# A change to a kernel

A Trainium2 kernel in raw Bass. Each change is traced through the code before it is run; then its result is given, and at the end why.

## The inputs

From the reference program:

~~~python
D_MODEL = 1024
BATCH = 1
SEQ = 256
DEPTH = 2
N_META = 16
BLOCK = 128
PAD = BLOCK - N_META
ROPE_THETA = 10000.0
NORM_EPS = 1e-6
MASK_VALUE = -1e30
MLA_HEADS = 8
MLA_Q_LORA = 256
MLA_KV_LORA = 128
MLA_NOPE = 64
MLA_ROPE = 32
MLA_V = 64
MLA_QK = MLA_NOPE + MLA_ROPE
SB_HEADS = 8
SB_HEAD_DIM = 64
DIFF_HEADS = 4
DIFF_HEAD_DIM = 64
DIFF_V_DIM = 2 * DIFF_HEAD_DIM
N_BRANCHES = 3
MLA_OUT = MLA_HEADS * MLA_V
SB_OUT = SB_HEADS * SB_HEAD_DIM
DIFF_QK = DIFF_HEADS * 2 * DIFF_HEAD_DIM
DIFF_OUT = DIFF_HEADS * DIFF_V_DIM
BRANCH_WIDTH = MLA_OUT + SB_OUT + DIFF_OUT
D_FF = 4 * D_MODEL
IN_SIZES = (MLA_Q_LORA, MLA_KV_LORA, MLA_ROPE,
            SB_OUT, SB_OUT, SB_OUT,
            DIFF_QK, DIFF_QK, DIFF_OUT,
            N_BRANCHES * D_MODEL)
IN_COLS = sum(IN_SIZES)
GRID_W = 64
CTX_LEN = 256
N_MIXERS = 4
MIX_RET, MIX_NAT, MIX_POOL, MIX_SWA = 0, 1, 2, 3
N_RET = len(range(MIX_RET, DEPTH, N_MIXERS))
N_NAT = len(range(MIX_NAT, DEPTH, N_MIXERS))
def setup_inputs(seed=0):
    out = dict(first_inputs(seed))
    for name, value in second_inputs(seed + 1).items():
        if name != "x":
            out[name + "_2"] = value
    return out
def setup_inputs(seed=0):
    import zlib
    import numpy as np
    out = dict(_drawn_inputs(seed))
    spreads = {}
    factors = {'ln1_g': 2.728,
     'mla_cq_norm_g': 8.0,
     'mla_ckv_norm_g': 8.0,
     'mla_q_norm_g': 8.0,
     'mla_k_norm_g': 8.0,
     'diff_q_norm_g': 5.307,
     'diff_k_norm_g': 5.942,
     'diff_lambda': 3.595,
     'diff_out_norm_g': 5.27,
     'gate_b': 8.0,
     'b_mod_2': 8.0,
     'norm_g_2': 8.0,
     'ret_gn_g_2': 8.0,
     'nat_rpb_2': 64.0,
     'final_norm_g_2': 8.575}
    for name, (base, spread) in spreads.items():
        noise = np.random.default_rng([zlib.crc32(name.encode()), seed]).standard_normal(out[name].shape)
        drawn = base * np.exp(spread * noise) if base else spread * noise
        out[name] = jnp.asarray(drawn.astype(out[name].dtype))
    for name, factor in factors.items():
        out[name] = (out[name] * factor).astype(out[name].dtype)
    return out
~~~

## The kernel

This version passes the check below. Parts that the changes do not touch are left out, as marked.

~~~python
from contextlib import ExitStack, contextmanager
import math
import numpy as np
import concourse.bass as bass
from concourse import mybir
F32 = mybir.dt.float32
F32R = mybir.dt.float32r
ACT = mybir.ActivationFunctionType
ALU = mybir.AluOpType
AX = mybir.AxisListType.X
P = 128
D = 1024
NC = D // P
NX, NM, NCTX = 256, 16, 256
T1 = NX + NM
T2 = NX + NCTX
DEPTH = 2
FF1 = 4096 // P
FF2 = 2816 // P
MH, MQK, MNOPE, MROPE, MV = 8, 96, 64, 32, 64
# ... lines 21 to 23 left out
NH, GW = 16, 64
KW = 16
EPS = 1e-6
MASK = -1e30
PW = 1024
# ... lines 29 to 34 stand in the diff
C_SBM = C_MSK + 432
C_MC = C_SBM + 384 + T1
C_MS = C_MC + T1
C_DC = C_MS + T1
# ... lines 39 to 47 left out
P_C = DEPTH * PL
P_BMOD = P_C
P_NG = P_BMOD + DEPTH * MODT
P_GN = P_NG + DEPTH * 3 * NC
# ... lines 52 to 55 left out
FIRST, LEAD = 3, 2
# ... lines 57 to 59 left out
assert UNIT_FILLS + len(SPREAD_FILL) == 16
# ... lines 61 to 71 left out
PT = 3 * 432
UR = 32
SUM_W, DK = 64, 64
# ... lines 75 to 92 left out
class Lane:
# ... lines 94 to 99 left out
    def take(self, sem, n=1, lag=0):
        c = self.count(sem)
        c.add(n)
        if c.reg is not None or c.static > lag:
            self.eng.wait_ge(sem, c.value(lag))
    def settle(self, sem):
        c = self.count(sem)
        if c.reg is not None or c.static:
            self.eng.wait_ge(sem, c.value())
    @contextmanager
    def loop(self, trips, counts):
# ... lines 111 to 117 left out
        for c, per in counts:
            assert c.static - c.entry == per, (c.static, c.entry, per)
            c.reg, c.per = None, 0
            c.static = c.entry + per * trips
def build_program(nc, t):
    ctx = ExitStack()
    with ctx:
        base = 16512
        place = [base]
        def sb(name, floats, dt=F32, at=None):
            if at is None:
                at = place[0]
                place[0] += 32 * -(-floats // 8)
            return nc.alloc_sbuf_tensor_at(name, [P, floats], dt, offset=at)
        def sem(name):
# ... lines 133 to 139 stand in the diff
        whi = sb("whi", RAW * PW, F32R)
        modraw, modprod = sb("modraw", 2 * MOD_W), sb("modprod", MOD_W)
        sq = sb("sq", 2 * T2)
        tmp = sb("tmp", 2 * T2)
        rs = sb("rs", T2)
# ... lines 145 to 157 stand in the diff
            return nc.alloc_sbuf_tensor_at(name, [P, floats], dt, offset=arena0 + 4 * at)
        qm, km = ar("qm", 0, 8 * T1), ar("km", 8 * T1, 8 * T1)
        o = 16 * T1
        sbq, sbk, dfq, dfk = (ar(n, o + 4 * T1 * i, 4 * T1) for i, n in enumerate(("sbq", "sbk", "dfq", "dfk")))
        o += 16 * T1
        vm, vs, vd = (ar(n, o + 1536 * i, 1536) for i, n in enumerate(("vm", "vs", "vd")))
        o += 3 * 1536
        outs1 = o
        ohi, olo = ar("ohi", o, 12 * T1, F32R), ar("olo", o + 12 * T1, 12 * T1, F32R)
        o += 24 * T1
        wuq, wukv = ar("wuq", outs1, 2 * 768), ar("wukv", outs1 + 1536, 1024)
        cqkv = ar("cqkv", outs1 + 2560, 3 * T1)
        krope = ar("krope", outs1 + 2560 + 3 * T1, T1)
        dout, dsq = ar("dout", 16 * T1, 4 * T1), ar("dsq", 20 * T1, 4 * T1)
        att = ar("att", o, 2624)
        stick_z0, stick_z1 = ar("stick_z0", outs1 + 8 * T1, 4 * T1), ar("stick_z1", outs1 + 20 * T1, 4 * T1)
        stick_z = ((stick_z0, 0, stick_z0, 768), (stick_z1, 0, stick_z1, 384), (att, 1952, att, 2336), (stick_z0, 384, stick_z1, 656))
        stick_l = (0, 1296)
        cb = ar("cb", AW - 2 * D, 2 * D)
# ... lines 177 to 188 stand in the diff
        dec = ar("dec", 19072, 4 * 256)
        prb = ar("prb", 20096, 6 * 256)
        gated = ar("gated", 20096 + 6 * 256, 512)
        rlo = ar("rlo", 0, 16 * T2, F32R)
        rhi = ar("rhi", 8192, 16 * T2, F32R)
        qn, kn = ar("qn", 0, 8 * NX), ar("kn", 2048, 8 * T2)
        vn = ar("vn", 6144, 4 * D)
        nhi, nlo = ar("nhi", 10240, 8 * NX, F32R), ar("nlo", 12288, 8 * NX, F32R)
        bia = ar("bia", 14336, 4 * 384 + 256)
        nsc = ar("nsc", 19072, 6 * 512)
        npt = ar("npt", 19072 + 6 * 512, 2 * 512)
        def gate_at(i):
            return (gates, i * T1) if i < 16 else (gates_h, (i - 16) * T1) if i < 23 else (gates_l, 0)
        ps = ctx.enter_context(nc.psum_tensor("ps", [P, 8 * 512], F32))
        def bank(b, lo=0, hi=512, p0=0, p1=P):
            return ps[p0:p1, b * 512 + lo:b * 512 + hi]
# ... lines 205 to 217 left out
        part_d, part_hi, part_lo = (sem(n) for n in ("hidden_ready", "hidden_hi_ready", "hidden_lo_ready"))
# ... lines 219 to 276 left out
        def _(pool):
            pool.memset(eps[:, :], EPS).then_inc(eps_set, 1)
            pool.memset(steady[:, :], 1.0).then_inc(eps_set, 1)
# ... lines 280 to 290 left out
            pool.wait_ge(rs_ready, 2 * DEPTH + 5)
# ... lines 292 to 298 left out
            for hh in range(NH):
# ... lines 300 to 307 left out
                if hh == 3:
                    pool.wait_ge(nlo_ready, (2 * DEPTH + 5) * NC)
# ... lines 310 to 313 left out
        def _(pe):
            lane = Lane(pe)
            ones, ident = con[:, C_ONES:C_ONES + P], con[:, C_ID:C_ID + P]
            def three(out, w_hi, w_lo, x_hi, x_lo, start, stop):
                pe.matmul(out, w_hi, x_hi, start=start, stop=False)
                pe.matmul(out, w_hi, x_lo, start=False, stop=False)
                return pe.matmul(out, w_lo, x_hi, start=False, stop=stop)
# ... lines 321 to 332 left out
            def first_tiles(T, w, count=FIRST, middle=None):
                banks = [new_bank() for _ in range(count)]
                pans = [panel() for _ in range(count)]
                def walk(k, js):
# ... lines 337 to 339 left out
                    for j in js:
                        wh, wl = pans[j]
# ... lines 342 to 355 left out
            def tiles(n, x_hi, x_lo, T, w, first=0, middle=None):
                if first:
                    first_tiles(T, w, first, middle)
                    n -= first
                def one():
                    b = new_bank()
                    wh, wl = panel()
                    for k in range(NC):
                        last = three(bank(b, 0, T), wh(k), wl(k), x_hi[:, k * w:k * w + T], x_lo[:, k * w:k * w + T], k == 0, k == NC - 1)
                    last.then_inc(panel_done, 1)
                trips, rest = divmod(n, 4)
                if trips:
                    with lane.loop(trips, [(lane.panel, 4), (lane.tile, 4)]):
                        for _ in range(4):
                            one()
                for _ in range(rest):
                    one()
            def feature(T):
                b = new_bank()
                wh, wl = panel()
# ... lines 376 to 378 left out
            def token_quarter(banks, q, tok, w):
                wh, wl = panel()
                for kk in range(2):
                    k = 2 * q + kk
                    for b, (c0, n) in zip(banks, tok):
                        xh, xl = xhi[:, k * w + c0:k * w + c0 + n], xlo[:, k * w + c0:k * w + c0 + n]
                        out = bank(b, 0, 512, 0, n)
                        pe.matmul(out, xh, wh(4 * kk, 512), start=(k == 0), stop=False)
                        pe.matmul(out, xl, wh(4 * kk, 512), start=False, stop=False)
                        last = pe.matmul(out, xh, wl(4 * kk, 512), start=False, stop=(k == NC - 1))
                last.then_inc(panel_done, 1)
            def token_tiles(groups, tok, w):
                for _ in range(groups):
                    banks = [new_bank() for _ in tok]
                    for q in range(4):
                        token_quarter(banks, q, tok, w)
# ... lines 395 to 411 left out
            def stats_last(T):
                sums_last(T)
                stay_busy(4, 7, 0)
                for i, c0 in enumerate(NORM_TILES[T]):
                    lane.take(diag_ready)
                    pe.matmul(bank(5 if c0 < 2 * P else 7, c0, c0 + P), ones, sq[:, i * P:(i + 1) * P], start=True, stop=True).then_inc(rs_spread, 1)
# ... lines 418 to 425 left out
            def residual_tiles(K, x_hi, x_lo, T, w, norm=None, ready=None):
                norm = T if norm is None else norm
                u = 0
                if K == NC:
                    pair = [(new_bank(), panel()) for _ in range(2)]
                    for k0, k1 in ((0, K - 2), (K - 2, K)):
                        for b, (wh, wl) in pair:
                            for k in range(k0, k1):
                                if b == pair[0][0] and k in (0, K - 2, K - 1):
                                    lane.take(ready, 1 if k else K - 2)
                                last = three(bank(b, 0, T), wh(k), wl(k), x_hi[:, k * w:k * w + T], x_lo[:, k * w:k * w + T], k == 0, k == K - 1)
                            if k1 == K:
                                last.then_inc(panel_done, 1)
                for m in range(2 if K == NC else 0, NC):
                    b = new_bank()
                    for k in range(K):
                        if m == 0 and ready is not None and (k == 0 or k >= K - 4):
                            lane.take(ready, 1 if k else K - 4)
                        if u == 0:
                            wh, wl = panel()
                        last = three(bank(b, 0, T), wh(u), wl(u), x_hi[:, k * w:k * w + T], x_lo[:, k * w:k * w + T], k == 0, k == K - 1)
                        u = (u + 1) % 8
                        if u == 0:
                            last.then_inc(panel_done, 1)
                        elif k == K - 1:
                            last.then_inc(tile_done, 1)
                if norm:
                    stats_first(norm)
                    stay_busy(12 if norm > T else 3 if norm == T2 else 5, 7, 0)
                    stats_last(norm)
# ... lines 456 to 485 left out
            def units():
# ... lines 487 to 509 left out
                pe.matmul(bank(7, 0, 2), con[0:64, C_ONES:C_ONES + P], sm[0:64, 40:42], start=True, stop=True).then_inc(lam_ps, 1)
# ... lines 511 to 554 left out
            for layer in range(DEPTH):
# ... lines 556 to 592 left out
                def latent_values(c):
                    b = new_bank()
                    for rows, v0, lo, hi, pt in ((16, 1024, 0, 272, 384), (P, 0, 0, 256, 0), (P, 512, 128, 256, 256)):
                        for j in range(2):
                            v, w_ = v0 + (2 * c + j) * MV, PT + j * 656 + pt
# ... lines 598 to 623 left out
                for hh in range(SH):
# ... lines 625 to 642 left out
                    if hh % 2:
                        lane.take(stick_ready, 2)
                        b, pair = new_bank(), (stick_bufs(hh - 1)[0], z)
                        for i in range(3):
                            for j in range(2):
                                p0, v0, w_ = 64 * j, (hh - 1 + j) * 64, pair[j]
# ... lines 649 to 670 left out
                def branch(mp, br):
                    wh, wl = panel()
                    for j in range(2):
                        b = new_bank()
                        for k in range(4):
                            c = (br * 4 + k) * T1
                            last = three(bank(b, 0, T), wh(4 * j + k), wl(4 * j + k), ohi[:, c:c + T], olo[:, c:c + T], k == 0, k == 3)
# ... lines 678 to 690 left out
                    branch(mp, br)
                residual_tiles(NC, mhi, mlo, T, T1, norm=0, ready=part_lo)
                tiles(FF1, xhi, xlo, T, T1, first=LEAD, middle=lambda: fold_sums(T))
# ... lines 694 to 709 stand in the diff
                            q = (r * 4 + kk) * T2
                            k = (r * 4 + 2 + kk) * T2
                            last = pe.matmul(bank(4 + i // 2, (i % 2) * 256, (i % 2) * 256 + 256), qk2[:, k + kt * P:k + (kt + 1) * P],
                                             qk2[:, q + q0:q + q0 + NX], start=(kk == 0), stop=(kk == 1))
                    last.then_inc(r_s, 1)
                def gate_panel():
# ... lines 716 to 727 stand in the diff
                    lane.take(r_p)
                    lane.take(r_vc)
                    for c in range(4):
# ... lines 731 to 743 left out
                    pe.matmul(bank(7), ones, sq[:, 0:T2], start=True, stop=True).then_inc(r_var, 1)
                    for _ in range(3):
                        gate_panel()
# ... lines 747 to 757 stand in the diff
                    for j in range(2):
                        p0 = 64 * j
                        pe.matmul(bank(4 + g % 2 * 2 + j), qn[p0:p0 + 64, c * NX + tt * P:c * NX + (tt + 1) * P], kn[p0:p0 + 64, c * T2:(c + 1) * T2], start=True, stop=True).then_inc(n_s, 1)
                def nat_values(g):
# ... lines 762 to 765 left out
                    for i in range(4):
                        for j in range(2):
                            v = i * D + (2 * c + j) * 64
                            last = pe.matmul(bank(N_OUT + c % 2, tt * P, (tt + 1) * P, 64 * j, 64 * j + 64), vn[:, v:v + 64], npt[:, j * 512 + i * P:j * 512 + (i + 1) * P], start=(i == 0), stop=(i == 3))
# ... lines 770 to 776 stand in the diff
                        nat_scores(1)
                wait_tiles(lane)
                assert lane.tile.slot(BANKS) in (N_TR, N_TR + 1)
                pe.wait_ge(n_mx, 2)
# ... lines 781 to 796 left out
                residual_tiles(8, nhi, nlo, NX, NX, ready=n_lo)
# ... lines 798 to 800 left out
        def _(act):
            lane = Lane(act)
            def split():
                if lane.split.reg is None and lane.split.static >= n_panels:
# ... lines 805 to 807 left out
                act.activation(whi[:, s * PW:(s + 1) * PW], raw[:, s * PW:(s + 1) * PW], ACT.Copy).then_inc(hi_split, 1)
# ... lines 809 to 815 left out
            def panels(n, body=None, extra=(), tiles_each=1, first=0):
                trips, rest = divmod(n, 4)
                if trips:
                    with lane.loop(trips, [(lane.panel, 4), (lane.split, 4), (lane.tile, 4 * tiles_each)] + [(lane.count(s), 4 * k) for s, k in extra]) as i:
                        for j in range(4):
                            next_panel()
                            if body:
                                body(i * 4 + (first + j))
                            lane.tile.add(tiles_each)
                for j in range(rest):
                    next_panel()
                    if body:
                        body(first + trips * 4 + j)
                    lane.tile.add(tiles_each)
            def col(tens, i, w, n):
                return tens[:, i * w:i * w + n] if isinstance(i, int) else tens[:, bass.ds(i * w, n)]
            def evacuated():
                act.wait_ge(bank_free[lane.tile.slot(BANKS)], lane.tile.round(BANKS) + 1)
            def squares(m, T):
                if m >= 3:
                    lane.take(acc_ready)
                act.activation(sq[:, (m % 2) * T2:(m % 2) * T2 + T] if m else tmp[:, 0:T], h[:, m * T2:m * T2 + T], ACT.Square).then_inc(sq_ready, 1)
            def squares_part(m, c0):
# ... lines 839 to 841 left out
                act.activation(sq[:, s:s + NX], h[:, m * T2 + c0:m * T2 + c0 + NX], ACT.Square).then_inc(sq_ready, 1)
            def root(T):
                lane.count(acc_ready).add()
                for b, i0, n in NORM_PARTS[T]:
                    lane.take(stat_done)
                    act.activation(sm[:, 48 + i0:48 + i0 + n], bank(b, i0 * SUM_W, (i0 + n) * SUM_W).rearrange("p (n x) -> p n x", x=SUM_W)[:, :, 0], ACT.Sqrt, bias=eps[:, 0:1], scale=1.0 / D).then_inc(root_done, 1)
            def norm(T, shifts=None, then=None, between=None):
# ... lines 849 to 855 stand in the diff
                    if shifts is None:
                        lane.take(nx_ready)
                        act.activation(xhi[:, c * w:c * w + T], tmp[:, (c % 2) * T2:(c % 2) * T2 + T], ACT.Copy).then_inc(nhi_ready, 1)
                    else:
                        segs = shifts(c)
                        for c0, n, sh in segs:
                            lane.take(nx_ready)
                            last = act.activation(xhi[:, c * w + c0:c * w + c0 + n], tmp[:, (c % 2) * T2 + c0:(c % 2) * T2 + c0 + n], ACT.Identity, bias=sh)
                        last.then_inc(nhi_ready, 1)
            def residual(K, T, norm_=None, gain=None):
                norm_ = T if norm_ is None else norm_
                for m, (ends, inside) in enumerate(residual_tiles_of(K)):
                    if m == NC - 1 and norm_ and gain is None:
# ... lines 869 to 880 left out
                    elif norm_:
                        evacuated()
                        if gain is not None:
                            act.activation(xhi[:, m * T1:m * T1 + T], h[:, m * T2:m * T2 + T], ACT.Identity, scale=par[:, gain + m:gain + m + 1]).then_inc(nhi_ready, 1)
                        squares(m, norm_)
                    lane.tile.add()
                if gain is not None:
# ... lines 888 to 903 left out
            for layer in range(DEPTH):
# ... lines 905 to 911 left out
                first = lane.tile.static
                panels(3)
                for i in range(3):
                    wait_tile(lane, first + i)
                act.activation(sq[:, 0:3 * T1], cqkv[:, :], ACT.Square).then_inc(low_sq, 1)
# ... lines 917 to 922 left out
                act.activation(rs[0:2, 0:T1], bank(4, 0, T1, 0, 2), ACT.Sqrt, bias=eps[0:2, 0:1], scale=con[0:2, C_RS2:C_RS2 + 1]).then_inc(low_rs, 1)
# ... lines 924 to 926 left out
                for i in range(2 * MH + 3):
                    lane.take(up_done)
                    b = lane.tile.slot(BANKS)
                    if i % 2 == 0:
                        if i < MH:
                            act.activation(qm[0:MQK, i * T1:(i + 1) * T1], bank(b, 0, T1, 0, MQK), ACT.Copy).then_inc(bank_free[b], 1)
                        elif i < 2 * MH:
                            j = i - MH
                            act.activation(km[0:MNOPE, j * T1:(j + 1) * T1], bank(b, 0, T1, 0, MNOPE), ACT.Copy).then_inc(bank_free[b], 1)
                        else:
                            j = i - 2 * MH
                            n = QT[j][1]
                            act.activation(vm[0:n, j * 512:(j + 1) * 512], bank(b, 0, 512, 0, n), ACT.Copy).then_inc(bank_free[b], 1)
# ... lines 940 to 944 left out
                def filler(n):
# ... lines 946 to 951 left out
                    if n < 8:
                        b = lane.tile.slot(BANKS)
                        dst = (sbq, sbk)[n // 4]
                        act.activation(dst[:, (n % 4) * T1:(n % 4 + 1) * T1], bank(b, 0, T1), ACT.Copy, scale=(0.125, 1.0)[n // 4]).then_inc(bank_free[b], 1)
                        lane.tile.add()
                    else:
                        for j, (c0, m) in enumerate(QT):
                            b = lane.tile.slot(BANKS)
                            act.activation((vs, vd)[n // 4 - 2][0:m, j * 512:(j + 1) * 512], bank(b, 0, 512, 0, m), ACT.Copy).then_inc(bank_free[b], 1)
# ... lines 961 to 967 left out
                for u in range(-1, len(src)):
                    if u + 1 < len(src):
# ... lines 970 to 974 left out
                        act.activation(sq[p0:p1, a * T1:(a + 1) * T1], tens[p0:p1, i * T1:(i + 1) * T1], ACT.Square).then_inc(u_sq, 1)
# ... lines 976 to 986 left out
                act.activation(sm[:, 42:44], bank(7, 0, 2), ACT.Exp).then_inc(lam_e, 1)
                if layer == 0:
                    act.activation(sm[:, DK:DK + 8], par[:, P_DEC:P_DEC + 2 * RH], ACT.Abs).then_inc(astep, 1)
                    lane.take(astep)
                    act.activation(sm[:, DK + 8:DK + 16], sm[:, DK:DK + 8], ACT.Exp, scale=-1.0).then_inc(dk_e, 1)
# ... lines 992 to 1008 left out
                def pair_hi(c):
                    b = lane.tile.slot(BANKS)
                    act.activation(ohi[:, c * T1:(c + 1) * T1], bank(b, 0, T1), ACT.Copy).then_inc(ohi_ready, 1)
# ... lines 1012 to 1014 left out
                for hh in range(MH):
# ... lines 1016 to 1021 left out
                    act.activation(att[:, pt:pt + 384], bank(6, 0, 384), ACT.Copy).then_inc(ptc_ready, 1)
# ... lines 1023 to 1026 left out
                def softplus(hh):
                    zs, ls = stick_bufs(hh)
                    lane.take(z_ready)
                    for v, w_ in zip(zs, ls):
                        act.activation(w_, v, ACT.Abs).then_inc(astep, 1)
                    lane.take(astep, 2)
                    for w_ in ls:
                        act.activation(w_, w_, ACT.Exp, scale=-1.0).then_inc(astep, 1)
# ... lines 1035 to 1064 left out
                for hh in range(DH):
# ... lines 1066 to 1068 left out
                    act.activation(att[:, 1728:1728 + 384], bank(6, 0, 384), ACT.Copy).then_inc(ptc_ready, 1)
                    act.activation(att[0:16, 1728 + 384:1728 + 656], bank(7, 0, 272, 0, 16), ACT.Copy).then_inc(ptm_ready, 1)
# ... lines 1071 to 1075 left out
                    act.activation(dout[:, hh * T1:(hh + 1) * T1], bank(b, 0, T1), ACT.Copy).then_inc(bank_free[b], 1)
                    lane.tile.add()
                lane.take(do_ps)
                act.activation(rs[0:DH, 0:T1], bank(4, 0, T1, 0, DH), ACT.Sqrt, bias=eps[0:DH, 0:1], scale=1.0 / P).then_inc(do_rs, 1)
# ... lines 1080 to 1090 left out
                for hh in range(DH):
                    lane.take(do_out)
                    c = 8 + hh
                    act.activation(ohi[:, c * T1:(c + 1) * T1], dout[:, hh * T1:(hh + 1) * T1], ACT.Copy).then_inc(ohi_ready, 1)
                for mp, br in BRANCH_ORDER:
# ... lines 1096 to 1101 left out
                    for j in range(2):
                        m = 2 * mp + j
                        lane.take(part_d)
                        act.activation(mhi[:, m * T1:m * T1 + T], mrg[:, (mp % 2 * 2 + j) * T1:(mp % 2 * 2 + j) * T1 + T], ACT.Copy).then_inc(part_hi, 1)
# ... lines 1106 to 1111 left out
                def hidden_hi(i):
                    b = lane.tile.slot(BANKS, -1)
                    lane.take(part_d)
                    act.activation(col(fhi, i, T1, T), sq[:, (b % 2) * T2:(b % 2) * T2 + T], ACT.Copy).then_inc(part_hi, 1)
                def squared(i, lag=2):
                    b = lane.tile.slot(BANKS)
                    act.wait_ge(bank_free[b], lane.tile.round(BANKS) + 1)
                    lane.take(part_lo, lag=lag)
                    act.activation(sq[:, (b % 2) * T2:(b % 2) * T2 + T], tmp[:, (b % 2) * T2:(b % 2) * T2 + T], ACT.Square).then_inc(part_d, 1)
# ... lines 1121 to 1127 left out
                for at, n in ((0, FF1),):
                    panels(1, first_hidden, extra=((part_lo, 1),), first=at)
                    panels(n - 1, next_hidden, extra=((part_d, 1), (part_lo, 1)), first=at + 1)
                    hidden_hi(at + n - 1)
                if layer == DEPTH - 1:
                    act.wait_ge(ctx_in, 16)
                residual(FF1, T, T1 if layer < DEPTH - 1 else T2)
                if layer + 1 < DEPTH:
                    load_up(layer + 1)
            def shifts(layer, j, T):
                def of(c):
                    at = layer * 2 * MODT + ((j * 3) * NC + c) * 2
                    return [(s * NX, NX, modv[:, at + s:at + s + 1]) for s in range(T // NX)]
                return of
            def swiglu(layer, j, T):
                norm(T, shifts(layer, j, T), then=ACT.Silu)
                def pair(i):
                    next_panel()
                    b = lane.tile.slot(BANKS)
                    act.activation(tmp[:, (b // 2) * T2:(b // 2) * T2 + T], bank(b, 0, T), ACT.Silu).then_inc(bank_free[b], 1)
                    lane.tile.add()
# ... lines 1149 to 1155 stand in the diff
                residual(FF2, T)
            def block2():
                lane.take(mod2_ready)
                swiglu(0, 0, T2)
                act.dma_start(rtab[:, :], t["rtab"]).then_inc(rtab_in, 16)
                lane.take(mod2_ready)
                norm(T2, shifts(0, 1, T2))
                def qk_copy(i0):
                    def body(i):
                        b = lane.tile.slot(BANKS)
                        hd, c = divmod(i, 2)
                        act.activation(qk2[:, (hd * 4 + i0 + c) * T2:(hd * 4 + i0 + c + 1) * T2], bank(b), ACT.Copy, scale=1.0 if i0 == 0 else RQK ** -0.5).then_inc(bank_free[b], 1)
# ... lines 1168 to 1173 left out
                def decay(r):
                    lane.take(r_arg)
                    act.activation(dec[:, 0:512], dec[:, 0:512], ACT.Exp)
                    act.activation(dec[:, 512:1024], rtab[:, R_F:R_F + 512], ACT.Exp, scale=sm[:, DK + 32 + r:DK + 33 + r])
                    act.activation(tmp[:, 0:512], rtab[:, R_G:R_G + 512], ACT.Exp, scale=sm[:, DK + 36 + r:DK + 37 + r]).then_inc(r_e, 1)
                for g in range(4):
                    for _ in range(3):
                        next_panel()
                    def evacuate():
                        for tt in range(4):
                            b = lane.tile.slot(BANKS)
                            if tt % 2 == 0:
                                dst = v2[:, g * 2048 + tt * 512:g * 2048 + (tt + 1) * 512]
                                if g == 1:
                                    act.activation(dst, bank(4 + tt), ACT.Copy).then_inc(wide_free, 1)
                                else:
                                    act.activation(dst, bank(b), ACT.Copy).then_inc(bank_free[b], 1)
# ... lines 1191 to 1200 left out
                def gated_hi(i):
                    lane.take(part_d)
                    act.activation(rhi[:, i * T2:(i + 1) * T2], gated[:, :], ACT.Copy).then_inc(part_hi, 1)
                for r in range(RH):
                    if r + 1 < RH:
                        decay(r + 1)
                    for c in range(4):
# ... lines 1208 to 1212 left out
                        act.activation(sq[:, s:s + T2], bank(b), ACT.Square).then_inc(r_sq, 1)
                        act.activation(qk2[:, (r * 4 + c) * T2:(r * 4 + c + 1) * T2], bank(b), ACT.Copy).then_inc(bank_free[b], 1)
# ... lines 1215 to 1217 left out
                    act.activation(rs[:, :], bank(7), ACT.Sqrt, bias=eps[:, 0:1], scale=1.0 / RV).then_inc(r_rs, 1)
# ... lines 1219 to 1236 left out
                def q_copy(i):
                    b = lane.tile.slot(BANKS)
                    act.activation(col(qn, i, NX, NX), bank(b, 0, NX), ACT.Copy, scale=64 ** -0.5).then_inc(bank_free[b], 1)
                panels(8, q_copy)
                def k_copy(i):
                    b = lane.tile.slot(BANKS)
                    act.activation(col(kn, i, T2, T2), bank(b), ACT.Copy).then_inc(bank_free[b], 1)
# ... lines 1244 to 1246 left out
                def evacuate_wide():
                    for tt in (0, 2):
                        act.activation(vn[:, tt * D:tt * D + 512], bank(4 + tt), ACT.Copy).then_inc(wide_free, 1)
                next_panel(evacuate_wide)
                def evacuate():
                    for tt in range(4):
                        b = lane.tile.slot(BANKS)
                        if tt % 2 == 0:
                            act.activation(vn[:, tt * D + 512:(tt + 1) * D], bank(b), ACT.Copy).then_inc(bank_free[b], 1)
                        lane.tile.add()
                def nat_exp(g):
                    for j in range(2):
# ... lines 1259 to 1261 left out
                        act.activation(v, v, ACT.Exp, bias=sm[:, a:a + 1], scale=-1.0, accum_out=sm[:, 6 + a:7 + a]).then_inc(n_e, 1)
                def nat_hi(c):
                    act.wait_ge(n_o, 2 * c + 2)
                    act.activation(nhi[:, c * NX:(c + 1) * NX], bank(N_OUT + c % 2, 0, 256), ACT.Copy).then_inc(n_hi, 1)
# ... lines 1266 to 1270 left out
                for g in range(NH):
# ... lines 1272 to 1275 left out
                    for j in range(2):
                        act.wait_ge(n_t, 2 * g + j + 1)
                        act.activation(npt[:, j * 512:(j + 1) * 512], bank(N_TR + j), ACT.Copy).then_inc(n_pt, 1)
# ... lines 1279 to 1287 left out
        def _(dve):
# ... lines 1289 to 1292 left out
            def split():
# ... lines 1294 to 1298 left out
                dve.tensor_tensor(wlo[:, s * PW:(s + 1) * PW], raw[:, s * PW:(s + 1) * PW], whi[:, s * PW:(s + 1) * PW].bitcast(F32), ALU.subtract).then_inc(lo_split, 1)
# ... lines 1300 to 1318 left out
            def col(tens, i, w, n):
                return tens[:, i * w:i * w + n] if isinstance(i, int) else tens[:, bass.ds(i * w, n)]
            def own(b):
                dve.wait_ge(bank_free[b], lane.tile.round(BANKS) + 1)
            def inverse_roots(T):
                for b, i0, n in NORM_PARTS[T]:
                    lane.count(stat_done).add()
                    lane.take(root_done)
                    dve.reciprocal(sm[:, 52 + i0:52 + i0 + n], sm[:, 48 + i0:48 + i0 + n]).then_inc(dstep if i0 + n < len(NORM_TILES[T]) else rs_ready, 1)
                    lane.take(dstep if i0 + n < len(NORM_TILES[T]) else rs_ready)
                    for i in range(i0, i0 + n):
                        dve.tensor_scalar(sq[:, i * P:(i + 1) * P], con[:, C_ID:C_ID + P], sm[:, 52 + i:53 + i], None, ALU.mult).then_inc(diag_ready, 1)
            def fold_roots(T):
# ... lines 1332 to 1334 left out
                dve.reciprocal(sm[:, 52:52 + n], sm[:, 48:48 + n]).then_inc(rs_ready, 1)
                lane.take(rs_ready)
                for i in range(n):
                    dve.tensor_scalar(rs[:, i * P:(i + 1) * P], con[:, C_ID:C_ID + P], sm[:, 52 + i:53 + i], None, ALU.mult).then_inc(diag_ready, 1)
            def norm(T, gains, w, shifts=None, between=None):
                inverse_roots(T)
                def low(c):
                    lane.take(nhi_ready)
                    v = tmp[:, (c % 2) * T2:(c % 2) * T2 + T]
                    hi = xhi[:, c * w:c * w + T].bitcast(F32)
                    if shifts is None:
                        dve.tensor_tensor(xlo[:, c * w:c * w + T], v, hi, ALU.subtract).then_inc(nlo_ready, 1)
                    else:
                        for c0, n, sh in shifts(c):
                            last = dve.scalar_tensor_tensor(xlo[:, c * w + c0:c * w + c0 + n], v[:, c0:c0 + n], sh, hi[:, c0:c0 + n], ALU.add, ALU.subtract)
                        last.then_inc(nlo_ready, 1)
                for c in range(NC):
                    if between:
                        between(c)
                    if c >= 2:
                        lane.take(nlo_ready)
                    segs = gains(c)
                    for c0, n, g in segs:
                        if c == 0:
                            lane.take(rs_spread, len(NORM_TILES[T]) // len(segs))
                        last = dve.scalar_tensor_tensor(tmp[:, (c % 2) * T2 + c0:(c % 2) * T2 + c0 + n], h[:, c * T2 + c0:c * T2 + c0 + n], g, bank(5 if c0 < 2 * P else 7, c0, c0 + n), ALU.mult, ALU.mult)
                        last.then_inc(nx_ready, 1)
                    if c:
                        low(c - 1)
                low(NC - 1)
                lane.take(nlo_ready, 2)
            def accumulate(m, T):
# ... lines 1367 to 1369 left out
                dve.tensor_tensor(tmp[:, 0:T], tmp[:, 0:T], sq[:, (m % 2) * T2:(m % 2) * T2 + T], ALU.add).then_inc(acc_ready, 1)
                lane.count(acc_ready).add()
            mod_count = Count()
            def mod_half():
# ... lines 1374 to 1380 left out
                for s in range(2):
# ... lines 1382 to 1386 left out
                    dve.tensor_tensor_reduce(w if s else modprod[:, :], w, cb[:, at:at + MOD_W], 1.0, c if half else 0.0, ALU.mult, ALU.add,
                                             modsum[:, 4 + 2 * m + s:5 + 2 * m + s] if half else c).then_inc(mod_step, 1)
                    done.add(1)
                if j == 3:
# ... lines 1391 to 1394 left out
                    dve.tensor_tensor(dst.rearrange("p (m s) -> p m s", s=2), modsum[:, 4:8].rearrange("p (m s) -> p m s", s=2), b.unsqueeze(2).broadcast_to([P, 2, 2]), ALU.add).then_inc(mod_step, 1)
                    done.add(1)
                mod_count.add()
            def residual(K, T, update, norm_=None, mod=None, between=None, gain=None):
                norm_ = T if norm_ is None else norm_
                def low(m):
                    lane.take(nhi_ready)
                    dve.scalar_tensor_tensor(xlo[:, m * T1:m * T1 + T], h[:, m * T2:m * T2 + T], par[:, gain + m:gain + m + 1], xhi[:, m * T1:m * T1 + T].bitcast(F32), ALU.mult, ALU.subtract).then_inc(nlo_ready, 1)
# ... lines 1403 to 1479 left out
            for layer in range(DEPTH):
# ... lines 1481 to 1529 left out
                dve.tensor_tensor(sm[0:64, 40:42], lam2[:, :, 0:1].rearrange("p a b -> p (a b)"), lam2[:, :, 1:2].rearrange("p a b -> p (a b)"), ALU.mult).then_inc(lam_prod, 1)
# ... lines 1531 to 1573 left out
                def pair_lo(c):
                    b = lane.tile.slot(BANKS)
                    lane.take(ohi_ready)
                    dve.tensor_tensor(olo[:, c * T1:(c + 1) * T1], bank(b, 0, T1), ohi[:, c * T1:(c + 1) * T1].bitcast(F32), ALU.subtract).then_inc(bank_free[b], 1)
# ... lines 1578 to 1635 left out
                for hh in range(SH):
# ... lines 1637 to 1639 left out
                    dve.tensor_tensor(zs[1], zs[1], bank(7, 0, 272, 0, 16), ALU.subtract).then_inc(arg_ready, 1)
# ... lines 1641 to 1656 left out
                for hh in range(DH):
# ... lines 1658 to 1667 left out
                    for i, (c0, n, rows) in enumerate(TILES3):
                        v, w_ = att[0:rows, at + c0:at + c0 + n], att[0:rows, at + 432 + c0:at + 432 + c0 + n]
# ... lines 1670 to 1683 left out
                for hh in range(DH):
                    v = dout[:, hh * T1:(hh + 1) * T1]
                    lane.take(do_b)
                    dve.scalar_tensor_tensor(v, v, sm[:, 45:46], bank(4 + hh, 0, T1), ALU.mult, ALU.mult).then_inc(do_out, 1)
                def merged_lo(mp):
                    for j in range(2):
                        m, at = 2 * mp + j, (mp % 2 * 2 + j) * T1
                        lane.take(part_hi)
                        dve.tensor_tensor(mlo[:, m * T1:m * T1 + T], mrg[:, at:at + T], mhi[:, m * T1:m * T1 + T].bitcast(F32), ALU.subtract).then_inc(part_lo, 1)
# ... lines 1693 to 1718 left out
                for hh in range(DH):
# ... lines 1720 to 1722 left out
                    dve.tensor_tensor(olo[:, c * T1:(c + 1) * T1], v, ohi[:, c * T1:(c + 1) * T1].bitcast(F32), ALU.subtract).then_inc(olo_ready, 1)
# ... lines 1724 to 1729 left out
                def hidden_lo(i):
                    b = lane.tile.slot(BANKS, -1)
                    w_ = sq[:, (b % 2) * T2:(b % 2) * T2 + T]
                    lane.take(part_hi)
                    dve.tensor_tensor(col(flo, i, T1, T), w_, col(fhi, i, T1, T).bitcast(F32), ALU.subtract).then_inc(part_lo, 1)
                    lane.count(part_lo).add()
# ... lines 1736 to 1738 left out
                panels(FF1 - 1, earlier_lo, extra=((part_hi, 1), (part_lo, 1)), first=1)
                hidden_lo(FF1 - 1)
                lane.settle(part_lo)
                lane.take(rs_spread, len(NORM_TILES[T]))
                step(dve.tensor_copy(rs[:, 0:T], bank(5, 0, T)))
                residual(FF1, T, add_folded, T1 if layer < DEPTH - 1 else T2, mod=lambda m, e: m < NC - 1 and (e % 2 == 0 or (e == 1 and m < 2)), between=decay_logs if layer == 0 else None)
# ... lines 1745 to 1747 left out
            def gains2(layer, j, T):
                at = (layer * 3 + j) * NC * 2
                return lambda c: [(s * NX, NX, gsc[:, at + 2 * c + s:at + 2 * c + s + 1]) for s in range(T // NX)]
            def shifts(layer, j, T):
                at = mod_at(layer, j, 0)
                return lambda c: [(s * NX, NX, modv[:, at + 2 * c + s:at + 2 * c + s + 1]) for s in range(T // NX)]
# ... lines 1754 to 1762 left out
                return update
            def halves(layer, j):
                ga = mod_at(layer, j, 2)
# ... lines 1766 to 1772 stand in the diff
                        mod_half()
                    a = lane.tile.slot(BANKS)
                    v, w_ = tmp[:, (a // 2) * T2:(a // 2) * T2 + T], sq[:, (a // 2) * T2:(a // 2) * T2 + T]
                    own(a)
                    lane.tile.add()
                    b = lane.tile.slot(BANKS)
                    def gated():
                        lane.settle(part_lo)
                        dve.tensor_tensor(w_, v, bank(b, 0, T), ALU.mult).then_inc(bank_free[b], 1)
                    next_panel(gated)
# ... lines 1783 to 1789 stand in the diff
                four = [(mod_count, 4), (lane.count(mod_landed[0]), 32), (lane.count(mod_landed[1]), 32), (lane.count(mod_step), 9)] if mod else []
                with lane.loop(2 * FF2 // 4, [(lane.panel, 4), (lane.split, 4), (lane.tile, 4), (lane.count(part_hi), 2), (lane.count(part_lo), 2)] + four) as i:
                    pair(i * 2)
                    pair(i * 2 + 1)
                lane.settle(part_lo)
                halves(layer, j)
                residual(FF2, T, add2(layer, j), mod=(lambda m, e: m < NC - 1 or e == 0) if mod else None)
                wait_tiles(lane)
            def block2():
                def modulations(layer, j):
# ... lines 1800 to 1802 left out
                    dst = gsc[:, 2 * at:2 * at + 2 * NC].rearrange("p (c s) -> p c s", s=2)
                    lane.settle(mod_step)
                    dve.scalar_tensor_tensor(dst, modv[:, sc:sc + 2 * NC].rearrange("p (c s) -> p c s", s=2), 1.0, g3, ALU.add, ALU.mult).then_inc(mod2_ready, 1)
                    lane.take(mod2_ready)
                modulations(0, 0)
# ... lines 1808 to 1814 stand in the diff
                    mod_half()
                    mod_half()
                dve.wait_ge(rtab_in, 16)
                def rope(hd):
# ... lines 1819 to 1829 left out
                    dve.tensor_tensor(x1, x1, t1, ALU.subtract)
                    dve.tensor_tensor(x2, x2, t2_, ALU.add).then_inc(rope_ready, 1)
                    lane.take(rope_ready)
                def decay_args(r):
                    step(dve.tensor_scalar(dec[:, 0:512], rtab[:, R_B:R_B + 512], sm[:, DK + 36 + r:DK + 37 + r], None, ALU.mult))
                    dve.scalar_tensor_tensor(dec[:, 0:512], rtab[:, R_A:R_A + 512], sm[:, DK + 32 + r:DK + 33 + r], dec[:, 0:512], ALU.mult, ALU.add).then_inc(r_arg, 1)
# ... lines 1836 to 1891 left out
                for r in range(RH):
# ... lines 1893 to 1895 left out
                    for c in range(1, 4):
# ... lines 1897 to 1899 left out
                        dve.tensor_tensor(sq[:, 0:T2], sq[:, 0:T2], sq[:, T2:2 * T2], ALU.add).then_inc(r_acc, 1)
# ... lines 1901 to 1911 left out
                    for c in range(4):
# ... lines 1913 to 1919 left out
                        lane.settle(part_lo)
# ... lines 1921 to 1923 left out
                        lane.take(part_hi)
                        dve.tensor_tensor(rlo[:, i * T2:(i + 1) * T2], gated[:, :], rhi[:, i * T2:(i + 1) * T2].bitcast(F32), ALU.subtract).then_inc(part_lo, 1)
                        lane.count(part_lo).add()
                lane.settle(part_lo)
                lane.settle(mod_step)
                residual(16, T2, add2(0, 1), mod=lambda m, e: True)
                wait_tiles(lane)
                modulations(0, 2)
                swiglu(0, 2, T2)
# ... lines 1933 to 1939 stand in the diff
                    mod_half()
                for _ in range(3):
                    next_panel()
                def evacuate_wide():
# ... lines 1944 to 1953 left out
                def nat_low(c):
                    dve.wait_ge(n_hi, c + 1)
                    dve.tensor_tensor(nlo[:, c * NX:(c + 1) * NX], bank(N_OUT + c % 2, 0, 256), nhi[:, c * NX:(c + 1) * NX].bitcast(F32), ALU.subtract).then_inc(n_lo, 1)
                def nat_biased(g):
# ... lines 1958 to 1961 left out
                    for j in range(2):
                        a, at = g % 3 * 2 + j, (s + j) * 384 + (2 - 2 * tt) * GW
                        window = bass.AP(tensor=bia[:, at:at + 256].tensor, offset=bia[:, at:at + 256].offset,
                                         ap=[list(bia[:, at:at + 256].ap[0]), [1536 - at, 2], [1, 256]])
                        dve.wait_ge(n_s, 2 * g + j + 1)
                        dve.tensor_tensor_reduce(two(nsc[:, a * 512:(a + 1) * 512]), two(bank(4 + g % 2 * 2 + j)), window, -1.0, -MASK, ALU.add, ALU.min, sm[:, a:a + 1]).then_inc(n_mx, 1)
# ... lines 1968 to 1973 left out
                for g in range(NH):
# ... lines 1975 to 1977 left out
                    for j in range(2):
                        v = nsc[:, (a + j) * 512:(a + j + 1) * 512]
                        dve.tensor_scalar(v, v, sm[:, 12 + a + j:13 + a + j], None, ALU.mult).then_inc(n_p, 1)
# ... lines 1981 to 1998 left out
def constants():
# ... lines 2000 to 2050 left out
    col = np.arange(P) % GW
# ... lines 2052 to 2140 left out
~~~

## The check

Each version is built for the chip and then run in the instruction-level simulator with its race detector on. The run must end, and the outputs must be finite and agree with the reference within bounds. A version can fail by a data race, a semaphore race, a deadlock, NaN or inf, wrong values, a read of memory that it has not written, or a refusal by the build. The simulator fills memory that was never written with NaN and refuses most reads of bytes that still belong to an earlier tile. The race detector takes semaphore waits and drains, with what follows from them, as order. Queue order serves between TensorE's matmuls and transposes, except in the row-tile case below; on another engine it does not order a compute instruction's write after an earlier compute instruction's read, whatever the distance. It also counts as data races, when nothing orders them, two engines on one PSUM bank and 32-partition quadrant, reads included; two matmuls from different row tiles of one tiling mode into one bank and quadrant; and two Pool instructions in which different Q7 cores both read or both write the same 16 partitions, the cores being counted from each operand's start partition. A wait on an engine's compute instruction covers its earlier compute instructions. Most reads of SBUF or PSUM bytes last written under another tensor's name are refused, padding included.

## Change 1, to the kernel above

~~~diff
--- before.py
+++ after.py
@@ -29,6 +29,7 @@
 RAW, AHEAD, BANKS = 4, 3, 4
 MODT = 9 * NC
 AW = 24576
+X2, G2 = T2 + 8, T2
 C_ONES, C_ID, C_ROW, C_P96, C_P128, C_TRI = (P * i for i in range(6))
 C_ROW2 = C_ROW + 63
 C_MSK = 6 * P
@@ -133,7 +134,7 @@
             return ctx.enter_context(nc.semaphore(name))
         h = sb("h", NC * T2)
         xhi_at = place[0]
-        xhi, xlo = sb("xhi", NC * T2, F32R), sb("xlo", NC * T2, F32R)
+        xhi, xlo = sb("xhi", NC * X2, F32R), sb("xlo", NC * X2, F32R)
         raw_at = place[0]
         raw = sb("raw", RAW * PW)
         wlo = nc.alloc_sbuf_tensor_at("wlo", [P, RAW * PW], F32R, offset=raw_at)
@@ -145,13 +146,16 @@
         con = sb("con", C_N)
         par = sb("par", P_N)
         modv = sb("modv", DEPTH * MODT * 2)
-        modsum, eps = sb("modsum", 8), sb("eps", 1)
-        arena0 = place[0]
-        assert arena0 % 2048 == xhi_at % 2048, (arena0, xhi_at)
-        place[0] += 4 * AW
+        modsum = sb("modsum", 8)
         steady = sb("steady", P)
         gsc = sb("gsc", DEPTH * 3 * NC * 2)
         sm = sb("small", DK + 40)
+        eps = sm[:, 46:47]
+        place[0] += 0
+        arena0 = place[0]
+        assert arena0 % 256 == xhi_at % 256, (arena0, xhi_at)
+        place[0] += 4 * AW
+        print("END", place[0], [hex(x) for x in (xhi_at, raw_at, arena0)])
         assert place[0] <= 229368, place[0] - 229368
         def ar(name, at, floats, dt=F32):
             assert at + floats <= AW, (name, at + floats)
@@ -177,12 +181,12 @@
         assert o + 2624 <= AW - 2 * D
         gates = ar("gates", 0, 16 * T1)
         gates_h = nc.alloc_sbuf_tensor_at("gates_h", [P, 7 * T1], F32, offset=xhi_at + 4 * NC * T1)
-        gates_l = nc.alloc_sbuf_tensor_at("gates_l", [P, T1], F32, offset=xhi_at + 4 * (NC * T2 + NC * T1))
+        gates_l = nc.alloc_sbuf_tensor_at("gates_l", [P, T1], F32, offset=xhi_at + 4 * (NC * X2 + NC * T1))
         mrg = ar("mrg", 20 * T1, 4 * T1)
         mhi, mlo = ar("mhi", 26 * T1, 8 * T1, F32R), ar("mlo", 34 * T1, 8 * T1, F32R)
         assert 42 * T1 <= outs1
         fhi, flo = ar("fhi", 0, FF1 * T1, F32R), ar("flo", FF1 * T1, FF1 * T1, F32R)
-        ghi, glo = ar("ghi", 0, FF2 * T2, F32R), ar("glo", FF2 * T2, FF2 * T2, F32R)
+        ghi, glo = ar("ghi", 0, FF2 * G2, F32R), ar("glo", FF2 * G2, FF2 * G2, F32R)
         qk2 = ar("qk2", 0, RH * 4 * T2)
         v2 = ar("v2", 8192, 4 * RH * RV)
         rtab = ar("rtab", 16384, R_N)
@@ -694,16 +698,16 @@
                 fold_spread(T)
                 residual_tiles(FF1, fhi, flo, T, T1, norm=T1 if layer < DEPTH - 1 else T2, ready=part_lo)
             def swiglu_pe(T):
-                tiles(2 * FF2, xhi, xlo, T, T2, first=FIRST)
-                residual_tiles(FF2, ghi, glo, T, T2, ready=part_lo)
+                tiles(2 * FF2, xhi, xlo, T, X2, first=FIRST)
+                residual_tiles(FF2, ghi, glo, T, G2, ready=part_lo)
             def block2():
                 swiglu_pe(T2)
-                tiles(16, xhi, xlo, T2, T2, first=FIRST)
+                tiles(16, xhi, xlo, T2, X2, first=FIRST)
                 tok = [(i * P, P) for i in range(4)]
-                token_tiles(1, tok, T2)
+                token_tiles(1, tok, X2)
                 for q in range(4):
-                    token_quarter((4, 5, 6, 7), q, tok, T2)
-                token_tiles(1, tok, T2)
+                    token_quarter((4, 5, 6, 7), q, tok, X2)
+                token_tiles(1, tok, X2)
                 def ret_scores(r):
                     for i, (kt, q0) in enumerate(((0, 0), (1, 0), (2, 0), (3, 0), (2, NX), (3, NX))):
                         for kk in range(2):
@@ -716,12 +720,12 @@
                     b = new_bank()
                     wh, wl = panel()
                     for k in range(NC):
-                        last = three(bank(b), wh(k), wl(k), xhi[:, k * T2:(k + 1) * T2], xlo[:, k * T2:(k + 1) * T2], k == 0, k == NC - 1)
+                        last = three(bank(b), wh(k), wl(k), xhi[:, k * X2:k * X2 + T2], xlo[:, k * X2:k * X2 + T2], k == 0, k == NC - 1)
                     last.then_inc(panel_done, 1)
                 lane.take(wide_free, 4)
                 lane.take(rope_ready)
                 ret_scores(0)
-                token_tiles(1, tok, T2)
+                token_tiles(1, tok, X2)
                 wait_tiles(lane)
                 lane.take(rope_ready, RH - 1)
                 for r in range(RH):
@@ -747,11 +751,11 @@
                 residual_tiles(16, rhi, rlo, T2, T2, ready=part_lo)
                 swiglu_pe(T2)
                 swiglu_pe(T2)
-                tiles(8, xhi, xlo, NX, T2, first=FIRST)
-                tiles(8, xhi, xlo, T2, T2)
+                tiles(8, xhi, xlo, NX, X2, first=FIRST)
+                tiles(8, xhi, xlo, T2, X2)
                 tok = [(i * P, P) for i in range(4)]
                 for q in range(4):
-                    token_quarter((4, 5, 6, 7), q, tok, T2)
+                    token_quarter((4, 5, 6, 7), q, tok, X2)
                 wait_tiles(lane)
                 def nat_scores(g):
                     c, tt = divmod(g, 2)
@@ -770,7 +774,7 @@
                     last.then_inc(n_o, 1)
                 banks = [new_bank() for _ in tok]
                 for q in range(4):
-                    token_quarter(banks, q, tok, T2)
+                    token_quarter(banks, q, tok, X2)
                     if q == 0:
                         lane.take(wide_free, 4)
                         nat_scores(0)
@@ -849,7 +853,7 @@
                 root(T)
                 if then:
                     act.preload_act_table(then)
-                w = T1 if shifts is None else T2
+                w = T1 if shifts is None else X2
                 for c in range(NC):
                     if between:
                         between(c)
@@ -1149,7 +1153,7 @@
                     next_panel()
                     evacuated()
                     lane.tile.add()
-                    act.activation(col(ghi, i, T2, T), sq[:, (b // 2) * T2:(b // 2) * T2 + T], ACT.Copy).then_inc(part_hi, 1)
+                    act.activation(col(ghi, i, G2, T), sq[:, (b // 2) * T2:(b // 2) * T2 + T], ACT.Copy).then_inc(part_hi, 1)
                 with lane.loop(2 * FF2 // 4, [(lane.panel, 4), (lane.split, 4), (lane.tile, 4)]) as i:
                     pair(i * 2)
                     pair(i * 2 + 1)
@@ -1766,7 +1770,7 @@
                 lane.settle(mod_step)
                 step(dve.tensor_scalar(modv[:, ga:ga + 2 * NC], modv[:, ga:ga + 2 * NC], 0.5, None, ALU.mult))
             def swiglu(layer, j, T, mod=True):
-                norm(T, gains2(layer, j, T), T2, shifts(layer, j, T))
+                norm(T, gains2(layer, j, T), X2, shifts(layer, j, T))
                 def pair(i):
                     next_panel()
                     if mod:
@@ -1783,7 +1787,7 @@
                     own(b)
                     lane.tile.add()
                     lane.take(part_hi)
-                    dve.tensor_tensor(col(glo, i, T2, T), w_, col(ghi, i, T2, T).bitcast(F32), ALU.subtract).then_inc(part_lo, 1)
+                    dve.tensor_tensor(col(glo, i, G2, T), w_, col(ghi, i, G2, T).bitcast(F32), ALU.subtract).then_inc(part_lo, 1)
                     lane.count(part_lo).add()
                     if mod:
                         mod_half()
@@ -1808,7 +1812,7 @@
                 dve.wait_ge(ctx_in, 16)
                 swiglu(0, 0, T2)
                 modulations(0, 1)
-                norm(T2, gains2(0, 1, T2), T2, shifts(0, 1, T2))
+                norm(T2, gains2(0, 1, T2), X2, shifts(0, 1, T2))
                 for i in range(16):
                     next_panel()
                     lane.tile.add()
@@ -1933,7 +1937,7 @@
                 modulations(1, 0)
                 swiglu(1, 0, T2)
                 modulations(1, 1)
-                norm(T2, gains2(1, 1, T2), T2, shifts(1, 1, T2))
+                norm(T2, gains2(1, 1, T2), X2, shifts(1, 1, T2))
                 for i in range(16):
                     next_panel()
                     lane.tile.add()
~~~

### Trace

1. Hunks in order.
   - Header: adds `X2, G2 = T2 + 8, T2`, that is 520 and 512.
   - Allocation: xhi and xlo become NC*X2 floats each.
   - Layout: steady, gsc and sm move in front of the arena; eps becomes `sm[:, 46:47]`; the modulus of the alignment assert drops from 2048 to 256; a print is added.
   - Aliases: gates_l moves to the new xlo base; ghi and glo are sized by G2.
   - PE: `swiglu_pe`, `tiles`, `token_tiles`, `token_quarter` and `gate_panel` take X2 as the stride of xhi/xlo, and G2 for ghi/glo.
   - ACT: `norm` takes w = X2 when shifts are given; the ghi column stride is G2.
   - DVE: `swiglu` and two direct `norm` calls take X2; the glo column stride is G2.
   - No wait, increment or PSUM bank changes.

2. Can the build still place everything? `sb` rounds each size to 32 bytes. xhi and xlo go from 4096 to 4160 floats, +256 bytes each, so +512 in all. The old eps took 32 bytes and is gone. steady is 128 floats = 512 bytes, gsc is 2*3*8*2 = 96 floats = 384, and sm is 104 floats = 416. Those three now precede the arena, so arena0 moves by 512 - 32 + 512 + 384 + 416 = 1792 bytes.

3. Alignment assert. base is 16512 and h is 16384 bytes, so xhi_at = 32896, which is 128 modulo 2048 and 128 modulo 256. The earlier version passed its assert, so the old arena0 was 128 modulo 2048. The shift of 1792 is 7*256, so the new arena0 is 128 modulo 256. `assert arena0 % 256 == xhi_at % 256` holds. The old modulus would have refused it, but that test is replaced.

4. End of space. C_N, P_N and MOD_W are not printed, but the old assert bounds the total. The old end was arena0 + 98304 + 1312 and had to be at most 229368, so old arena0 was at most 129752. With arena0 = 128 + 2048k, the largest choice is k = 63, giving 129152 and an old end of 228768. The new end adds 512 - 32 = 480, so at most 229248. The limit of 229368 keeps 120 bytes at worst. `place[0] += 0` and the print change nothing.

5. Are the aliases still inside the intended tensors? gates_h starts 8*272 = 2176 floats into xhi and is 7*272 = 1904 long, ending at 4080, below 4160. gates_l sits at xhi_at + 4*(4160 + 2176). xlo begins exactly 4160 floats after xhi, since 4160 is a multiple of 8, so gates_l covers floats 2176 to 2448 of xlo. Layer code uses xhi and xlo at stride T1 up to 2176, which ends where the gates begin. With the old NC*T2 in that line, gates_l would have begun 64 floats inside the live xlo columns; the hunk closes that.

6. Stride agreement, first swiglu of block 2. DVE `norm(T, gains2(...), X2, shifts(...))` writes xlo at c*520 + c0, with c0 in {0, 256} and n = 256. ACT writes xhi at `c * w + c0` with w = X2. c = 0 covers 0..511, c = 4 covers 2080..2591, c = 7 covers 3640..4151, below 4160. DVE's `low` reads `hi = xhi[:, c * w:c * w + T]` at the same 520.

7. PE reads. `tiles(2 * FF2, xhi, xlo, T, X2, first=FIRST)` reads k*w to k*w+T: k = 0 gives 0..511, k = 7 gives 3640..4151. `first_tiles` gets w passed in; its inner lines are left out. `gate_panel` reads `k * X2:k * X2 + T2`. `token_quarter` reads k*w + c0 with n = 128 and c0 up to 384, ending at 3640 + 512. The narrow `tiles(8, xhi, xlo, NX, X2, first=FIRST)` reads only the first 256 of each column. Every operand is a plain run of at most 512 fp32 columns in one bank, and 2080-byte steps keep the start aligned to the element.

8. Could the 8-float gaps be read? Floats 512..519 of each column are not written by the block-2 norm and may last have been written as gates_h or gates_l, which a read under the xhi name would meet as another tensor's bytes. No printed reader takes more than T2 from a column start, and `(k + 1) * X2` appears nowhere as an end. The old `xhi[:, k * T2:(k + 1) * T2]` was rewritten to end at `k * X2 + T2`, which avoids precisely this.

9. Callers that might have been missed at T2. The printed DVE calls `swiglu(0, 0, T2)`, `swiglu(0, 2, T2)` and `swiglu(1, 0, T2)` go through the altered function, and the norms for (0,1) and (1,1) are edited one by one. ACT's single `w` covers all its norms with shifts. On PE, the block-2 users of xhi are all changed; `residual_tiles(16, rhi, rlo, T2, T2, ...)` uses other tensors. `feature` and `accumulate` have unprinted lines; the layer blocks keep T1 throughout, in `residual`'s gain form too (`xhi[:, m * T1:m * T1 + T]`). Nothing printed mixes 512 with 520.

10. ghi and glo: G2 equals T2, so size 22*512 = 11264 each, glo at 11264 and ending at 22528, within AW = 24576. PE reads with w = G2 and ACT/DVE write at i*G2. These are renamings.

11. eps. Pool's `pool.memset(eps[:, :], EPS)` now writes sm column 46; slicing a slice is already done with `v[:, c0:c0 + n]`, so `eps[0:2, 0:1]` and `eps[0:DH, 0:1]` build. sm is allocated a line earlier. Does anything overwrite column 46? Printed users near it are 40:42, 42:44 and 45:46 below, and 48..51 (roots) and 52..55 (reciprocals) above; nat uses 0..17; decay uses 64 up. Column 46 is free in every printed line. The name of the bytes is "small" for both the write and the reads, and the eps_set increment stays on the memset. Some sm lines are left out and cannot settle more than this.

12. Added order hazards? No instruction was added or removed, and no buffer gained an overlap: moving steady, gsc and sm changes addresses only, and wlo still shares raw_at with raw as before under its unchanged waits. xhi and xlo writes at stride 520 touch the same PE reads under the same nhi_ready and nlo_ready counts. Bytes 4096..4159 are new to each tensor, written only by c = 7 and read only by k = 7.

13. Weighing: the riskiest new access is the k = 7 column read at 3640..4151 beside gaps that hold older names; it is closed by producers using `c * w` with w = X2 and readers ending at T2. Next comes column 46 of sm, free in the printed code, then space, bounded at 229248 of 229368. The forecast is that the version builds and passes, with the remaining doubt in unprinted users of xhi or of sm column 46.

Verdict before the run: it passes the check (chance of passing: 88 in 100).

### Result

The version passed the check. It also gave the right result on a Trainium2 chip.

## Why change 1 passed

A near version read memory that it had not written, or went out of bounds:

~~~text
RuntimeError: Attempt to read data for sbuf tensor cb_88 (id: 45) accessed memory that's potentially conflicting with
  - glo_98 (line 161, 
~~~

From that version to this one:

~~~diff
--- before.py
+++ after.py
@@ -29,6 +29,6 @@
 RAW, AHEAD, BANKS = 4, 3, 4
 MODT = 9 * NC
-AW = 24512
-X2, G2 = T2 + 8, T2 + 16
+AW = 24576
+X2, G2 = T2 + 8, T2
 C_ONES, C_ID, C_ROW, C_P96, C_P128, C_TRI = (P * i for i in range(6))
 C_ROW2 = C_ROW + 63
@@ -147,11 +147,12 @@
         par = sb("par", P_N)
         modv = sb("modv", DEPTH * MODT * 2)
-        modsum, eps = sb("modsum", 8), sb("eps", 1)
+        modsum = sb("modsum", 8)
         steady = sb("steady", P)
         gsc = sb("gsc", DEPTH * 3 * NC * 2)
         sm = sb("small", DK + 40)
-        place[0] += 224
+        eps = sm[:, 46:47]
+        place[0] += 0
         arena0 = place[0]
-        assert arena0 % 2048 == xhi_at % 2048, (arena0, xhi_at)
+        assert arena0 % 256 == xhi_at % 256, (arena0, xhi_at)
         place[0] += 4 * AW
         print("END", place[0], [hex(x) for x in (xhi_at, raw_at, arena0)])
~~~

The fit that decides is in the arena, between `glo` and `cb`. With G2 = 512, `glo = ar("glo", FF2 * G2, FF2 * G2, F32R)` covers floats 11264 to 22528. `cb = ar("cb", AW - 2 * D, 2 * D)` begins at 24576 - 2048 = 22528, so the two meet with no gap. `X2, G2 = T2 + 8, T2` and the context line `AW = 24576` keep it so. The kernel before the change had the same ends.

The near version had AW = 24512 and G2 = 528. There `glo` ran from 11616 to 23232 and `cb` began at 22464, so they shared 768 floats. `mod_half` reads `cb[:, at:at + MOD_W]` inside the `swiglu` loop that writes `glo`; the message names this pair, `cb_88` and `glo_98`. With G2 = 512 alone and the smaller AW, 64 floats would still overlap (not run).

The larger AW costs 256 bytes. Dropping the 224-byte pad and the 32-byte `eps` tensor returns exactly that, and the weakened assert, `% 256`, allows the new start of the arena.

The deciding rule, that most reads of bytes last written under another tensor's name are refused, comes from the check and the message.

The trace in hindsight. The forecast was right, but by an incomplete cause: `cb` was never tested. Step 10 decided it too early: "ending at 22528, within AW = 24576" is true, yet the bound that matters is `cb` at 22528, which is met exactly. Step 13 therefore named column 7 of `xhi` as riskiest.

Step 8 is false where gaps "of each column" may hold "gates_h or gates_l". `gates_h` (2176 to 4080) covers only the gaps at 2592, 3112 and 3632, and `gates_l` (2176 to 2448) covers none. Step 12 is false in "Bytes 4096..4159 are new to each tensor, written only by c = 7 and read only by k = 7": these are floats, not bytes, and column 7 ends at 4151, so no printed line writes or reads floats 4152 to 4159.

The sums of steps 2 to 7 recount correctly. Steps 7, 9 and 11 leaned on left-out lines for `first_tiles`, `feature` and further `sm` users; the pass settles those doubts for this check.

To carry over. When a change alters the stride or size of arena tensors placed by hand, compare each new end with the start of the neighbour that is live at the same time, here `cb` counted down from AW, and not only with the arena's end.
